# A change to a kernel

A Trainium2 kernel in raw Bass. Each change is traced through the code before it is run; then its result is given, and at the end why.

## The inputs

From the reference program:

~~~python
D_MODEL = 1024
BATCH = 1
SEQ = 512
DEPTH = 2
N_MIXERS = 2
N_A = (DEPTH + 1) // 2
N_B = DEPTH // 2
A_HEADS = 16
A_KV_HEADS = 4
A_GROUP = A_HEADS // A_KV_HEADS
A_HEAD_DIM = 64
A_QKV = A_HEADS * A_HEAD_DIM + 2 * A_KV_HEADS * A_HEAD_DIM
WINDOW = 128
BLK = 128
B_HEADS = 16
Q_LORA = 384
KV_LORA = 256
NOPE_DIM = 64
ROPE_DIM = 32
V_DIM = 64
B_IN = Q_LORA + KV_LORA + ROPE_DIM
ROPE_THETA = 10000.0
D_FF = int(math.ceil(8 * D_MODEL / 3 / 256) * 256)
EPS = 1e-6
NEG = -1e30
kernel_name = "hybrid_swa_sink_alibi_mla_swiglu_encoder"
_drawn_inputs = setup_inputs
def setup_inputs(seed: int = 0) -> dict:
    key = jax.random.key(seed)
    ks = jax.random.split(key, 20)
    def w(k, shape, fan_in):
        return jax.random.normal(k, shape, jnp.float32) * (fan_in ** -0.5)
    def gain(k, shape):
        return 1.0 + 0.02 * jax.random.normal(k, shape, jnp.float32)
    x = jax.random.normal(ks[0], (BATCH, SEQ, D_MODEL), jnp.float32)
    offset = jax.random.randint(ks[1], (BATCH, 1), 0, 1024, dtype=jnp.int32)
    positions = offset + jnp.arange(SEQ, dtype=jnp.int32)[None, :]
    return {
        "x": x,
        "positions": positions,
        "norm_mix": gain(ks[2], (DEPTH, D_MODEL)),
        "norm_ffn": gain(ks[3], (DEPTH, D_MODEL)),
        "a_w_qkv": w(ks[4], (N_A, D_MODEL, A_QKV), D_MODEL),
        "a_sink": 0.5 * jax.random.normal(ks[5], (N_A, A_HEADS), jnp.float32),
        "a_w_o": w(ks[6], (N_A, A_HEADS * A_HEAD_DIM, D_MODEL), A_HEADS * A_HEAD_DIM),
        "b_w_in": w(ks[7], (N_B, D_MODEL, B_IN), D_MODEL),
        "b_g_q": gain(ks[8], (N_B, Q_LORA)),
        "b_g_kv": gain(ks[9], (N_B, KV_LORA)),
        "b_w_uq": w(ks[10], (N_B, Q_LORA, B_HEADS * (NOPE_DIM + ROPE_DIM)), Q_LORA),
        "b_w_ukv": w(ks[11], (N_B, KV_LORA, B_HEADS * (NOPE_DIM + V_DIM)), KV_LORA),
        "b_w_o": w(ks[12], (N_B, B_HEADS * V_DIM, D_MODEL), B_HEADS * V_DIM),
        "ffn_w_gu": w(ks[13], (DEPTH, D_MODEL, 2 * D_FF), D_MODEL),
        "ffn_w_down": w(ks[14], (DEPTH, D_FF, D_MODEL), D_FF),
        "final_norm": gain(ks[15], (D_MODEL,)),
    }
def setup_inputs(seed=0):
    import zlib
    import numpy as np
    out = dict(_drawn_inputs(seed))
    spreads = {}
    factors = {'norm_mix': 5.948,
     'norm_ffn': 2.866,
     'a_sink': 5.193,
     'b_g_q': 8.0,
     'b_g_kv': 8.0,
     'final_norm': 2.86}
    for name, (base, spread) in spreads.items():
        noise = np.random.default_rng([zlib.crc32(name.encode()), seed]).standard_normal(out[name].shape)
        drawn = base * np.exp(spread * noise) if base else spread * noise
        out[name] = __import__('jax').numpy.asarray(drawn.astype(out[name].dtype))
    for name, factor in factors.items():
        out[name] = (out[name] * factor).astype(out[name].dtype)
    return out
~~~

## The kernel

This version passes the check below. Parts that the changes do not touch are left out, as marked.

~~~python
from contextlib import ExitStack
import numpy as np
import concourse.bass as bass
from concourse import mybir
F32 = mybir.dt.float32
F32R = mybir.dt.float32r
I32 = mybir.dt.int32
ALU = mybir.AluOpType
ACT = mybir.ActivationFunctionType
AX_X = mybir.AxisListType.X
P = 128
D = 1024
# ... lines 13 to 20 left out
QL, KVL, ROPE, NOPE = 384, 256, 32, 64
B_IN = QL + KVL + ROPE
QK = NOPE + ROPE
DFF = 2816
FB = DFF // P
HALF = FB // 2
EPS = 1e-6
MASKED = -1e36
SLOT = HALF * P
SA = 1 + 3 * P
C_K, C_V, C_Q, C_WOA = 0, 2, 4, 10
C_FFN0 = C_WOA + KD
C_HALF = 2 * HALF + KD
C_LAT = C_FFN0 + 2 * C_HALF
C_B = C_LAT + 4
C_WOB = C_B + 2 * GROUPS
C_FFN1 = C_WOB + KD
C_END = C_FFN1 + 2 * C_HALF
W_COLS = KD * P
W_DOWN = HALF * P
W_LAT = 2 * B_IN
W_UQ = QL // P * HG * QK
W_UKV = KVL // P * HG * 2 * HD
U_K, U_WOA = 0, 2
U_FFN0 = U_WOA + KD
U_B = U_FFN0 + 2 * C_HALF
U_WOB = U_B + 4 * GROUPS
U_FFN1 = U_WOB + KD
T_A = KD
A_KB = [(0, 2), (0, 3), (1, 3), (2, 2)]
A_T0 = [0, 2, 5, 8]
A_TG = 10
A_BLOCKS = GROUPS * NT
A_SCORE_BANKS = (0, 1, 2, 7)
def a_keys(b):
    return A_KB[b % NT]
# ... lines 57 to 63 stand in the diff
B_PROJ_Q = [[0, 1, 2, 3], [8, 9, 10, 11], [14, 16, 18, 19], [22, 24, 26, 27]]
B_PROJ_K = [[4, 6], [12, 13], [20, 21], [28, 29]]
B_PROJ_V = [[5, 7], [15, 17], [23, 25], [30, 31]]
B_FREED = [(1, 1), (1, 2), (1, 3), (1, 4), (0, 1), (0, 2), (0, 3), (0, 4), (1, 5), (1, 6), (1, 7), (1, 8), (0, 5), (0, 6), (1, 9), (0, 7), (1, 10), (0, 8), (1, 11), (1, 12), (0, 9), (0, 10), (1, 13), (0, 11), (1, 14), (0, 12), (1, 15), (1, 16), (0, 13), (0, 14), (0, 15), (0, 16)]
O_NORM0, O_A = 0, 1
O_NORM1 = O_A + 4 * GROUPS
O_B = O_NORM1 + 1
O_NORM3 = O_B + 2 * GROUPS
S_A = 16
S_B = S_A + 16 * GROUPS
INV_FREQ = np.float32(10000.0) ** (-np.arange(16, dtype=np.float32) * np.float32(2.0) / np.float32(32))
ROUND = 12582912.0
SLOPES = [float(np.float32(2.0 ** (-8.0 * (i + 1) / HEADS))) for i in range(HEADS)]
TAB_STEPS = 21
LRS_KV, LRS_Q = 6, 7
def two_pi_parts():
    rest, parts = 2.0 * np.pi, []
    for _ in range(4):
        m, e = np.frexp(rest)
        part = float(np.ldexp(np.floor(m * 2048.0), int(e) - 11))
        parts.append(part)
        rest -= part
    return parts
def build(nc, x, positions, norm_mix, norm_ffn, a_w_qkv, a_sink, a_w_o, b_w_in, b_g_q, b_g_kv,
          b_w_uq, b_w_ukv, b_w_o, ffn_w_gu, ffn_w_down, final_norm, out):
    ctx = ExitStack()
    with ctx:
        place = {"at": (nc.sbuf_base + 63) // 64 * 64}
        top = nc.sbuf_usable_end
        def tile_at(name, shape, dtype, offset):
            size = 4 * int(np.prod(shape[1:]))
            assert offset + size <= top, (name, offset + size, top)
            return nc.alloc_sbuf_tensor_at(name, shape, dtype, offset=offset), offset + (size + 31) // 32 * 32
# ... lines 97 to 117 left out
        ident = tile("ident", [P, P])
# ... lines 119 to 123 left out
        g_q = tile("g_q", [P, QL // P])
        g_kv = tile("g_kv", [P, KVL // P])
# ... lines 126 to 132 left out
        cos_n = tile("cos_n", [P, NT, ROPE])
        sin_n = tile("sin_n", [P, NT, ROPE])
# ... lines 135 to 144 left out
                ("av", [P, NT, GROUPS, 2 * HD], F32R), ("oa_tmp", [P, 2 * P], F32), ("oa_sum", [P, 2 * P], F32)])
        near = [tile_at(f"near{qb}", [P, 3 * P], F32, scratch + scratch_size + qb * 4 * SLOT + 4 * W_COLS)[0]
                for qb in range(NT)]
        (k_f,) = region(scratch + 36 * 1024, [("k_f", [P, 2, T], F32)])
        q_raw0, q_raw1, q_hi0, q_hi1, q_lo0, q_lo1 = region(scratch + 49184, [
            ("q_raw0", [P, W_COLS], F32), ("q_raw1", [P, W_COLS], F32),
            ("q_hi0", [P, W_COLS], F32R), ("q_hi1", [P, W_COLS], F32R),
            ("q_lo0", [P, W_COLS], F32R), ("q_lo1", [P, W_COLS], F32R)])
        q01_raw, q01_hi, q01_lo = (q_raw0, q_raw1), (q_hi0, q_hi1), (q_lo0, q_lo1)
        pos_k, pos_q, dist_i = region(ot_start + 16 * 1024, [
            ("pos_k", [P, T], I32), ("pos_q", [P, NT], I32), ("dist_i", [P, NT, 3 * P], I32)])
        pos_r, pos_f, inv_f, ang, turns, turns_hi, half_sin = region(scratch + 44 * 1024, [
            ("pos_r", [P, NT], I32), ("pos_f", [P, NT], F32), ("inv_f", [P, 16], F32), ("ang", [P, NT, 16], F32),
            ("turns", [P, NT, 16], F32), ("turns_hi", [P, NT, 16], F32), ("half_sin", [P, NT, 16], F32)])
        f_hi, f_lo, gate_t, gate_s, hid = region(ot_start, [
            ("f_hi", [P, HALF, T], F32R), ("f_lo", [P, HALF, T], F32R),
            ("gate_t", [P, T], F32), ("gate_s", [P, T], F32), ("hid", [P, T], F32)])
        sq1, ss1, h_fin, g_fin = region(scratch + 48 * 1024, [
            ("sq1", [P, 2, T], F32), ("ss1", [P, T], F32),
            ("h_fin", [P, 2, T], F32), ("g_fin", [P, KD, P], F32)])
        (out_n,) = region(x_start, [("out_n", [P, NT, D], F32)])
        bq_hi, bq_lo, bk_hi, bk_lo = region(x_start, [
            ("bq_hi", [P, HG, T], F32R), ("bq_lo", [P, HG, T], F32R),
            ("bk_hi", [P, HG, T], F32R), ("bk_lo", [P, HG, T], F32R)])
        cq_hi, cq_lo, ckv_hi, ckv_lo, q_n, bv, o_tmp, o_sum, s_b, bpt_hi, bpt_lo, rope_a = region(scratch, [
            ("cq_hi", [P, QL // P, T], F32R), ("cq_lo", [P, QL // P, T], F32R),
            ("ckv_hi", [P, KVL // P, T], F32R), ("ckv_lo", [P, KVL // P, T], F32R),
            ("q_n", [P, NT, HG * QK], F32),
            ("bv", [P, NT, HG, 2 * HD], F32R), ("o_tmp", [P, T], F32), ("o_sum", [P, T], F32),
            ("s_b", [P, 2, HG, T], F32),
            ("bpt_hi", [P, 2, NT, T], F32R), ("bpt_lo", [P, 2, NT, T], F32R),
            ("rope_a", [P, T], F32)])
        krope_t = ss1
# ... lines 178 to 184 stand in the diff
        x_in = [sem(f"x_in{i}") for i in range(NT)]
        gain_in = sem("gain_in")
        small_in = sem("small_in")
        pos_in = sem("pos_in")
        near_in = sem("near_in")
        oa_read = sem("oa_read")
        oa_rounded = sem("oa_rounded")
        q01_in = [sem("q0_in"), sem("q1_in")]
        q01_hi_ready = sem("q01_hi_ready")
        q01_ready = sem("q01_ready")
        q01_used = sem("q01_used")
        k_f_ready = sem("k_f_ready")
        k_hi_half = sem("k_hi_half")
        k_lo_half = sem("k_lo_half")
        ks_ready = sem("ks_ready")
        kx_in = sem("kx_in")
        v_done = sem("v_done")
        a_read = sem("a_read")
        q_tmp_ready = sem("q_tmp_ready")
        gfin_in = sem("gfin_in")
        w_in = [sem(f"w_in{i}") for i in range(2)]
        w_hi_ready = sem("w_hi_ready")
        w_ready = sem("w_ready")
        w_used = sem("w_used")
        pool_consts = sem("pool_consts")
        vec_consts = sem("vec_consts")
        q_gain_ready = sem("q_gain_ready")
        near_p = sem("near_p")
        near_v = sem("near_v")
        tab_v = sem("tab_v")
        tab_a = sem("tab_a")
        proj_done = sem("proj_done")
        proj_free = sem("proj_free")
        q_out_ready = sem("q_out_ready")
        pt_done = sem("pt_done")
        pt_hi_ready = sem("pt_hi_ready")
        pt_free = sem("pt_free")
        s_done = sem("s_done")
        o_done = sem("o_done")
        o_hi_ready = sem("o_hi_ready")
        o_free = sem("o_free")
        o_read = sem("o_read")
        o_rounded = sem("o_rounded")
        x_sq_ready = sem("x_sq_ready")
        h_act = sem("h_act")
        x_hi_ready = sem("x_hi_ready")
        x_ready = sem("x_ready")
        sq_ready = sem("sq_ready")
        ss_ready = sem("ss_ready")
        st_done = sem("st_done")
        ms_ready = sem("ms_ready")
        rms_n = sem("rms_n")
        rs_step = sem("rs_step")
        rs_n_ready = sem("rs_n_ready")
        rs_spread = sem("rs_spread")
        q_hi_ready = sem("q_hi_ready")
        q_ready = sem("q_ready")
        kp_hi_ready = sem("kp_hi_ready")
        v_hi_ready = sem("v_hi_ready")
        v_ready = sem("v_ready")
        sinkcol_ready = sem("sinkcol_ready")
        max_ready = sem("max_ready")
        exp_ready = sem("exp_ready")
        rsum_ready = sem("rsum_ready")
        p_ready = sem("p_ready")
        lat_done = sem("lat_done")
        lat_q_ready = sem("lat_q_ready")
        lat_kv_ready = sem("lat_kv_ready")
        lsq_ready = sem("lsq_ready")
        kv_sq_ready = sem("kv_sq_ready")
        lrms_ready = sem("lrms_ready")
# ... lines 256 to 261 stand in the diff
        silu_ready = sem("silu_ready")
        silu_rs_ready = sem("silu_rs_ready")
        f_hi_ready = sem("f_hi_ready")
        f_ready = sem("f_ready")
        out_ready = [sem("out_ready_v"), sem("out_ready_a")]
        out_sent = sem("out_sent")
        def wait(eng, s, value):
            eng.wait_ge(s, value)
            if not isinstance(value, int):
                eng.nop(nofuse=True)
        def wait_on(eng, s, value):
            eng.wait_ge(s, value)
        def f(ap):
            return ap.bitcast(F32)
        def raw_part(s, cols, kv):
            w = w_raw[s][:, 0:cols]
            return w if not kv else w.rearrange("p (b c d) -> p b c d", c=2, d=HD)
        def split_part(w, s, cols, kv):
            w = w[s][:, 0:cols]
            return w if not kv else w.rearrange("p (c b d) -> p b c d", c=2, d=HD)
        class Norm:
            def __init__(self, number, gain, block_sem, block_base, tiles, sums, o_index):
                self.number, self.gain, self.base = number, gain, KD * number
                self.block_sem, self.block_base = block_sem, block_base
                self.sq, self.ss = tiles
                self.sums, self.o_index = sums, o_index
        K_ORDER = [6, 7, 4, 5, 0, 1, 2, 3]
        K_HALVES = (slice(W_COLS // 2, W_COLS), slice(0, W_COLS // 2))
        later = (sq1, ss1)
        U_DOWN0 = U_FFN0 + C_HALF + 2 * HALF
        U_DOWN1 = U_FFN1 + C_HALF + 2 * HALF
        norms = [
            Norm(0, 0, None, None, (None, None), sums_n[:], O_NORM0),
# ... lines 295 to 304 left out
        uq_v = b_w_uq[0].rearrange("(k p) (g n) -> p k g n", p=P, n=HG * QK)
# ... lines 306 to 308 left out
        def _(sp):
# ... lines 310 to 363 left out
            for i in range(4):
                load(C_LAT // 2 + i // 2, i % 2, in_v[:, 2 * i:2 * i + 2, :], B_IN)
            with sp.Fori(0, GROUPS) as g:
                load(C_B // 2 + g, 0, uq_v[:, :, g, :], HG * QK)
# ... lines 368 to 379 left out
        def _(pool):
# ... lines 381 to 396 left out
            pool.memset(ident[:], 0.0).then_inc(pool_consts, 1)
            pool.wait_ge(pool_consts, 1)
            pool.affine_select(out=ident[:], in_=ident[:], compare_op=ALU.not_equal, fill=1.0, base=0,
# ... lines 400 to 515 left out
                    if second:
                        w_split_hi(c2 + j + 1, 1, cols)
                    wait(pool, silu_ready, j0 + j + 1)
                    pool.tensor_tensor(gate_s[:], gate_s[:], rs_t[:], ALU.mult).then_inc(silu_rs_ready, 1)
                    if not (first or second):
                        w_split_hi(c2 + j + 1, 1, cols)
                hidden(0, W_COLS, first=half == 0)
                hidden(1, W_COLS, second=half == 0)
                with pool.Fori(2, HALF - 1) as j:
                    hidden(j, W_COLS)
                hidden(HALF - 1, W_DOWN)
                def pair(i, cols, first=False):
                    for s in range(2):
                        if cols:
                            w_split_hi(c2 + HALF + 1 + i, s, cols)
                        if n is not None:
                            sum_squares(n, 2 * i + s, s, first=first and s == 0)
                pair(0, W_DOWN, first=True)
                with pool.Fori(1, KD // 2 - 1) as i:
                    pair(i, W_DOWN)
                pair(KD // 2 - 1, next_cols)
            wo_phase(norms[1], C_WOA)
            ffn_half(0, 0, None, W_COLS)
            pool.wait_ge(pos_in, 16)
            for i in range(ROPE // 2):
                pool.memset(inv_f[:, i:i + 1], float(INV_FREQ[i])).then_inc(pool_consts, 1)
            ffn_half(0, 1, norms[2], W_LAT)
            w_split_hi(C_LAT // 2 + 1, 0, W_LAT)
            w_split_hi(C_LAT // 2 + 1, 1, W_LAT)
            w_split_hi(C_B // 2, 0, W_UQ)
            w_split_hi(C_B // 2, 1, W_UKV, kv=True)
            pool.wait_ge(lrs_step, LRS_KV)
            for t in range(NT):
# ... lines 549 to 555 stand in the diff
                    .then_inc(krope_pool, 1)
            for hd in (2, 3):
                pool.wait_ge(krope_pool, hd - 1)
                pool.tensor_tensor(bk_lo[NOPE:QK, hd, :], krope_t[NOPE:QK, :], f(bk_hi[NOPE:QK, hd, :]),
                                   ALU.subtract).then_inc(krope_pool, 1)
            pool.wait_ge(krope_pool, 4)
            def normalise(hd, qb):
                u = HG * hd + qb
                pool.wait_ge(rsum_ready, 16 * GROUPS + u + 1)
                view = s_b[:, hd % 2, qb, :]
                pool.tensor_scalar(view, view, stat[:, 2, u % 8:u % 8 + 1], 1.0, ALU.mult, ALU.mult) \
                    .then_inc(p_ready, 1)
            def b_w_hi(g, s):
                cols = W_COLS if g == GROUPS else (W_UQ, W_UKV)[s]
                w_split_hi(C_B // 2 + g, s, cols, kv=cols == W_UKV and g < GROUPS)
            def o_split(pair):
                pool.wait_ge(o_read, 2 * pair + 2)
                pool.tensor_scalar(ot_hi[:, pair, :], o_sum[:], 1.0, 1.0, ALU.mult, ALU.mult).then_inc(o_rounded, 1)
                pool.wait_ge(o_rounded, pair + 1)
                pool.tensor_tensor(ot_lo[:, pair, :], o_sum[:], f(ot_hi[:, pair, :]), ALU.subtract).then_inc(o_free, 1)
            def b_w_rest(g, s):
                c2 = C_B // 2 + g
                cols = W_COLS if g == GROUPS else (W_UQ, W_UKV)[s]
                kv = s == 1 and g < GROUPS
                pool.wait_ge(w_hi_ready, 2 * c2 + s + 1)
                pool.wait_ge(w_ready, 2 * c2 + s)
                pool.tensor_tensor(split_part(w_lo, s, cols, kv), raw_part(s, cols, kv), f(split_part(w_hi, s, cols, kv)),
                                   ALU.subtract).then_inc(w_ready, 1)
            b_w_hi(1, 0)
            normalise(0, 0)
            b_w_rest(1, 0)
            normalise(0, 1)
            normalise(0, 2)
# ... lines 589 to 650 left out
        def _(act):
            def split_x(n, m, b, src=None):
                src = h[:, m, :] if src is None else src
                wait(act, n.block_sem, n.block_base + m + 1)
                if n.gain is not None:
                    act.activation(x_hi[:, m, :], src, ACT.Copy, scale=gains[:, n.gain, m, :]) \
# ... lines 657 to 668 left out
            def x_high(pos):
                act.wait_ge(pt_done, pos + 1)
                act.activation(x_hi[:, K_ORDER[pos], :], banks[K_ORDER[pos]][:], ACT.Copy,
                               scale=gains[:, 0, K_ORDER[pos], :]).then_inc(x_hi_ready, 1)
            def take_h(m):
                act.wait_ge(x_ready, K_ORDER.index(m) + 1)
                act.activation(h[:, m, :], banks[m][:], ACT.Copy).then_inc(h_act, 1)
            def q01_high(i):
                act.wait_ge(q01_in[i], 16)
                act.activation(q01_hi[i][:], q01_raw[i][:], ACT.Copy).then_inc(q01_hi_ready, 1)
# ... lines 679 to 706 left out
            for m in range(2):
                act.wait_ge(k_f_ready, m + 1)
                act.activation(ks_hi[:, m, :], k_f[:, m, :], ACT.Copy).then_inc(kp_hi_ready, GROUPS)
            def a_q_hi(m):
# ... lines 711 to 713 left out
                act.activation(aq_hi[:, m // 2 % 2, m % 2, :], q_tmp[:, m % 2, :], ACT.Copy).then_inc(q_hi_ready, 1)
            def a_v_hi(t):
# ... lines 716 to 720 left out
                act.activation(av[:, t, :, 0:HD], bank.rearrange("p (g d) -> p g d", g=GROUPS), ACT.Copy,
# ... lines 722 to 730 left out
            def a_pt_hi(b, i):
                unit = a_unit(b, i)
                act.wait_ge(pt_done, unit + 1)
                if i == 0 and b >= 2:
                    act.wait_ge(o_done, b - 1)
                act.activation(apt_hi[:, b % 2, i, :], banks[3 + unit % 2][:], ACT.Copy).then_inc(pt_hi_ready, 1)
            def a_w_hi(c2, s):
# ... lines 738 to 740 left out
                act.activation(w_hi[s][:, 0:W_COLS], w_raw[s][:, 0:W_COLS], ACT.Copy).then_inc(w_hi_ready, 1)
            def a_o_shift(b):
# ... lines 743 to 745 left out
                act.activation(oa_tmp[0:HD, :], banks[5][HD:P, 0:2 * P], ACT.Copy)
                act.activation(oa_tmp[HD:P, :], banks[5][0:HD, 2 * P:4 * P], ACT.Copy).then_inc(o_hi_ready, 1)
            oa_sum_q = oa_sum[:].rearrange("p (a q) -> p a q", a=2)
            def a_o_hi(b):
                act.wait_ge(oa_read, b + 1)
                act.activation(ot_hi_q[:, b // NT, :, b % NT, :], oa_sum_q, ACT.Copy).then_inc(oa_rounded, 1)
# ... lines 752 to 822 left out
            def ffn_half(layer, half, n):
                u0 = (U_FFN0, U_FFN1)[layer] + half * C_HALF
                j0 = (2 * layer + half) * HALF
                with act.Fori(0, HALF) as j:
# ... lines 827 to 829 left out
                    act.activation(f_hi[:, j, :], hid[:], ACT.Copy).then_inc(f_hi_ready, 1)
# ... lines 831 to 840 left out
            def lat_copy(t):
# ... lines 842 to 845 left out
                act.activation(lat[:, t, 0:QL], banks[2 * t][:, 0:QL], ACT.Copy).then_inc(lat_q_ready, 1)
            def lat_square(t):
# ... lines 848 to 850 left out
                act.activation(lat_sq[:], lat[:, t, 0:QL], ACT.Square, scale=QL ** -0.5,
                               accum_out=lat_stat[:, 0, t:t + 1]).then_inc(lsq_ready, 1)
            def b_pt_hi(unit, src, dst, scale):
                wait(act, pt_done, unit + 1)
                act.activation(dst, src, ACT.Copy, scale=scale).then_inc(pt_hi_ready, 1)
            def cq_high(half):
                for b in range(QL // P):
                    u = half * 3 + b
                    b_pt_hi(T_BPRE + u, lat_banks[u][:, 0:T // 2], cq_hi[:, b, half * T // 2:(half + 1) * T // 2],
# ... lines 860 to 871 left out
            act.activation(lat_stat[:, 1, :], lat_stat[:, 0, :], ACT.Sqrt).then_inc(lrms_ready, 1)
            cq_high(1)
            act.wait_ge(lsq_ready, NT)
            act.activation(lat_sq[:, 0:8], lat_sq[:, 0:8], ACT.Exp, scale=0.0)
            def b_q_out(g, t):
                if t == 0 and g:
                    act.wait_ge(pt_done, T_B + B_Q[g - 1][3] + 1)
                u = B_PROJ_Q[g][t]
                act.wait_ge(proj_done, u + 1)
                src = banks[6 + u % 2] if g else first_q_banks[t]
                act.activation(q_n[:, t, :], src[:, 0:HG * QK], ACT.Copy,
                               scale=q_scale[:, t:t + 1]).then_inc(q_out_ready, 1)
            def b_k_hi(g, i):
                u = B_PROJ_K[g][i]
                act.wait_ge(proj_done, u + 1)
                for b in range(2):
                    act.activation(bk_hi[0:NOPE, 2 * i + b, :], banks[6 + u % 2][b * HD:(b + 1) * HD, :], ACT.Copy) \
                        .then_inc(kp_hi_ready, 1)
            def b_q_hi(g, hd):
                u = T_B + B_Q[g][hd]
                act.wait_ge(pt_done, u + 1)
                act.activation(bq_hi[0:QK, hd, :], banks[3 + u % 2][0:QK, :], ACT.Copy).then_inc(pt_hi_ready, 1)
            bv_v = bv[:].rearrange("p t n d -> p (t n d)").rearrange("p (x c d) -> p x c d", c=4, d=HD)
            def b_v_hi(g, i):
                if i == 0:
                    act.wait_ge(o_done, 4 * GROUPS + HG * g)
                u = B_PROJ_V[g][i]
                act.wait_ge(proj_done, u + 1)
                act.activation(bv_v[:, 4 * i:4 * i + 4, ::3, :],
                               banks[6 + u % 2][:].rearrange("p (t s d) -> p t s d", t=4, s=2), ACT.Copy) \
                    .then_inc(v_hi_ready, 1)
            act.wait_ge(lrs_step, LRS_Q)
            for t in range(NT):
# ... lines 905 to 912 stand in the diff
                u = HG * hd + qb
                if hd >= 2 and qb == 0:
                    act.wait_ge(pt_done, T_B + B_T[hd - 2][3] + 1)
                act.wait_ge(max_ready, u + 1)
                act.activation(s_b[:, hd % 2, qb, :], banks[u % 3][:], ACT.Exp, bias=stat[:, 0, u % 8:u % 8 + 1],
                               accum_out=stat[:, 1, u % 8:u % 8 + 1]).then_inc(exp_ready, 1)
            def pt_hi(hd, i):
                u = T_B + B_T[hd][i]
                act.wait_ge(pt_done, u + 1)
                act.activation(bpt_hi[:, hd % 2, i, :], banks[3 + u % 2][:], ACT.Copy).then_inc(pt_hi_ready, 1)
            def o_shift(hd):
                act.wait_ge(o_done, 4 * GROUPS + hd + 1)
                if hd >= 2:
                    act.wait_ge(o_read, hd - 1)
                here, there = (slice(hd % 2 * HD, (hd % 2 + 1) * HD), slice((1 - hd % 2) * HD, (2 - hd % 2) * HD))
                act.activation(o_tmp[here, :], banks[5][there, :], ACT.Copy).then_inc(o_hi_ready, 1)
            def o_hi(pair):
                act.wait_ge(o_read, 2 * pair + 2)
                act.activation(ot_hi[:, pair, :], o_sum[:], ACT.Copy).then_inc(o_rounded, 1)
            b_q_hi(0, 0)
            b_k_hi(0, 0)
            b_q_hi(0, 1)
            b_v_hi(0, 0)
            b_q_hi(0, 2)
            krope_copy(1)
            expo(0, 0)
            expo(0, 1)
            expo(0, 2)
            b_k_hi(0, 1)
            b_v_hi(0, 1)
            expo(0, 3)
            b_q_hi(0, 3)
            for g in range(GROUPS):
# ... lines 946 to 1056 left out
            act.wait_ge(pt_free, T_FIN + KD)
            for t in (1, 3):
                act.activation(out_n[:, t, :], out_n[:, t, :], ACT.Copy, scale=rs_n[:, 2 * t:2 * t + 1]) \
                    .then_inc(out_ready[1], 1)
        @block.tensor
        def _(pe):
# ... lines 1063 to 1099 left out
            def spread(n):
# ... lines 1101 to 1103 left out
                for t in range(NT):
                    last = pe.transpose(banks[5][:, t * P:(t + 1) * P],
                                        rs_n[:, 2 * t:2 * t + 1].to_broadcast([P, P]), ident[:])
# ... lines 1107 to 1120 left out
            for t in range(NT):
                pe.wait_ge(x_in[t], 16)
                for m in K_ORDER:
                    last = pe.transpose(banks[m][:, t * P:(t + 1) * P], x_n[:, t, m * P:(m + 1) * P], ident[:])
                    if t == NT - 1:
                        last.then_inc(pt_done, 1)
            pe.wait_ge(h_act, 1)
            pe.wait_ge(x_ready, 1)
            for i in range(8):
                pe.matmul(banks[6][:, 0:P], ident[:], ident[:], start=True, stop=True)
# ... lines 1131 to 1189 left out
            def a_turn(b, i):
# ... lines 1191 to 1193 left out
                else:
                    pe.wait_ge(pt_free, unit - 1)
                for j, hd in enumerate((0, 2, 1, 3)):
                    if i == 0 and j != 2:
                        pe.wait_ge(p_ready, 4 * b + hd + 1)
                    last = pe.transpose(banks[3 + unit % 2][:, j * P:(j + 1) * P],
                                        s_a[:, b % 2, hd, 1 + i * P:1 + (i + 1) * P], ident[:])
                last.then_inc(pt_done, 1)
            def a_values(b, i):
                k0, nk = a_keys(b)
                pe.wait_ge(pt_free, a_unit(b, i) + 1)
# ... lines 1205 to 1314 left out
            def ffn_half(layer, half, n, fin=None):
# ... lines 1316 to 1348 left out
                def turn(m0, s):
                    pe.wait_ge(proj_free, U_DOWN1 + m0 + s + 1)
                    pe.wait_ge(pt_free, T_FIN + m0 + s - 1)
                    for t in range(NT):
                        last = pe.transpose(banks[3 + s][:, t * P:(t + 1) * P], h_fin[:, s, t * P:(t + 1) * P], ident[:])
                    last.then_inc(pt_done, 1)
# ... lines 1355 to 1371 left out
            def lat_turn(bank, b, ts):
                for i, t in enumerate(ts):
                    last = pe.transpose(bank[:, i * P:(i + 1) * P], lat[:, t, b * P:(b + 1) * P], ident[:])
                last.then_inc(pt_done, 1)
            def cq_turn(half):
                for b in range(QL // P):
                    lat_turn(lat_banks[half * 3 + b], b, (2 * half, 2 * half + 1))
            for c in range(4):
                pe.wait_ge(w_ready, C_LAT + c + 1)
                for t in range(NT):
# ... lines 1382 to 1386 left out
                    for kk in range(2):
                        k = 2 * c + kk
                        if t == 0:
                            pe.wait_ge(x_ready, norms[2].base + k + 1)
                        wh, wl = w_block(c % 2, B_IN, kk)
                        xh, xl = x_hi[:, k, t * P:(t + 1) * P], x_lo[:, k, t * P:(t + 1) * P]
                        for half, (a, b) in enumerate(((0, QL), (QL, B_IN))):
                            last = product(banks[2 * t + half][:, 0:b - a], xh, xl, wh[:, a:b], wl[:, a:b],
                                           k == 0, k == KD - 1)
                    if c == 3 and t < NT - 1:
                        last.then_inc(lat_done, 1)
                    if c == 3 and t == 2:
                        pe.wait_ge(lat_q_ready, 2)
                        pe.wait_ge(lat_kv_ready, 2)
                        pe.wait_ge(ms_ready, 3)
                        cq_turn(0)
                last.then_inc(w_used, 1)
            def proj_bank(u):
                if u >= 2:
                    by_act, count = B_FREED[u - 2]
                    pe.wait_ge(q_out_ready if by_act else proj_free, count if by_act else U_B + count)
                return banks[6 + u % 2]
            def b_q(g, t, mark=False):
                if t == 0:
                    pe.wait_ge(w_ready, C_B + 2 * g + 1)
                u = B_PROJ_Q[g][t]
                bank = proj_bank(u) if g else first_q_banks[t]
                for k in range(QL // P):
                    if g == 0 and t % 2 == 0:
                        pe.wait_ge(pt_free, T_BPRE + 3 * (t // 2) + k + 1)
                    wh, wl = w_block(0, HG * QK, k)
                    ch, cl = cq_hi[:, k, t * P:(t + 1) * P], cq_lo[:, k, t * P:(t + 1) * P]
                    last = product(bank[:, 0:HG * QK], ch, cl, wh, wl, k == 0, k == QL // P - 1, mark and k == 0)
                last.then_inc(proj_done, 1)
            def b_k(g, i, mark=False):
                if i == 0:
                    pe.wait_ge(w_ready, C_B + 2 * g + 2)
                bank = proj_bank(B_PROJ_K[g][i])
                for k in range(KVL // P):
                    wh, wl = (w[1][:, k * HG * HD + i * P:k * HG * HD + (i + 1) * P] for w in (w_hi, w_lo))
                    last = product(bank[:], wh, wl, ckv_hi[:, k, :], ckv_lo[:, k, :], k == 0, k == KVL // P - 1,
                                   mark and k == 0)
                last.then_inc(proj_done, 1)
            def b_v(g, i, mark=False):
                bank = proj_bank(B_PROJ_V[g][i])
                for t in (2 * i, 2 * i + 1):
                    o = bank[:, t % 2 * HG * HD:(t % 2 + 1) * HG * HD]
                    for k in range(KVL // P):
                        wh, wl = (w[1][:, W_UKV // 2 + k * HG * HD:W_UKV // 2 + (k + 1) * HG * HD]
                                  for w in (w_hi, w_lo))
                        ch, cl = ckv_hi[:, k, t * P:(t + 1) * P], ckv_lo[:, k, t * P:(t + 1) * P]
                        last = product(o, ch, cl, wh, wl, k == 0, k == KVL // P - 1, mark and k == 0 and t == 2 * i)
                last.then_inc(proj_done, 1)
            def b_turn_q(g, hd, mark=False):
# ... lines 1441 to 1447 stand in the diff
                    if mark and t == 0:
                        last.then_inc(w_used, 1)
                last.then_inc(pt_done, 1)
            b_q(0, 0)
            pe.wait_ge(lat_q_ready, NT)
            pe.wait_ge(lat_kv_ready, NT)
            cq_turn(1)
            b_q(0, 1)
# ... lines 1456 to 1476 stand in the diff
                        pe.wait_ge(krope_pool, 4)
                u = HG * hd + qb
                pe.wait_ge(exp_ready, S_B - S_A + (u - 2 if u >= 3 else 0))
                q = (slice(0, QK), n, slice(qb * P, (qb + 1) * P))
                k = (slice(0, QK), n, slice(None))
                product(banks[u % 3][:], bq_hi[q], bq_lo[q], bk_hi[k], bk_lo[k], True, True, mark).then_inc(s_done, 1)
            def transposes(hd, i, mark=False):
                u = T_B + B_T[hd][i]
                pe.wait_ge(pt_free, u - 1)
                for qb in range(NT):
                    if i == 0:
                        pe.wait_ge(p_ready, 16 * GROUPS + HG * hd + qb + 1)
                    last = pe.transpose(banks[3 + u % 2][:, qb * P:(qb + 1) * P],
                                        s_b[:, hd % 2, qb, i * P:(i + 1) * P], ident[:])
                    if mark and qb == 0:
                        last.then_inc(w_used, 1)
                last.then_inc(pt_done, 1)
            def values(hd, i, mark=False):
                g, n = divmod(hd, HG)
                pe.wait_ge(pt_free, T_B + B_T[hd][i] + 1)
                if i == 0 and n == 0:
                    pe.wait_ge(proj_free, U_B + B_FREED[B_PROJ_V[g][1]][1])
                if i == 0:
                    if hd:
                        pe.wait_ge(o_read, hd)
                    else:
                        pe.wait_ge(o_free, O_B)
                first = pe.matmul(banks[5][:], bv[:, i, n, :], bpt_lo[:, n % 2, i, :], start=i == 0, stop=False)
                if mark:
                    first.then_inc(w_used, 1)
                last = pe.matmul(banks[5][:], bv[:, i, n, :], bpt_hi[:, n % 2, i, :], start=False, stop=i == NT - 1)
                if i == NT - 1:
# ... lines 1509 to 1669 left out
        def _(dve):
# ... lines 1671 to 1744 left out
            dve.nop().then_inc(pt_free, KD)
# ... lines 1746 to 1803 left out
            def a_pt_lo(b, i):
                unit = a_unit(b, i)
                dve.wait_ge(pt_hi_ready, unit - T_A + 1)
                dve.tensor_tensor(apt_lo[:, b % 2, i, :], banks[3 + unit % 2][:], f(apt_hi[:, b % 2, i, :]),
                                  ALU.subtract).then_inc(pt_free, 1)
# ... lines 1809 to 1916 left out
            def ffn_half(layer, half, n, next_cols, mid=None):
# ... lines 1918 to 1948 left out
                def turned(m, s):
                    wait(dve, pt_done, T_FIN + m + 1)
                    dve.tensor_tensor(out_n_v[:, :, m, :], banks[3 + s][:].rearrange("p (t n) -> p t n", t=NT),
                                      g_fin[:, m, :].unsqueeze(1).to_broadcast([P, NT, P]), ALU.mult) \
                        .then_inc(pt_free, 1)
                final = n is not None and n.gain is None
                def pair(i, cols):
                    for s in range(2):
                        m = 2 * i + s
                        if final and not (isinstance(i, int) and i == 0):
                            wait(dve, pt_done, T_FIN + m - 1)
# ... lines 1960 to 1979 left out
            def angles():
                dve.wait_ge(pool_consts, 2 + ROPE // 2)
# ... lines 1982 to 2011 left out
            def kv_squares(t):
                dve.wait_ge(lat_kv_ready, t + 1)
                view = lat[:, t, QL:QL + KVL]
                dve.tensor_tensor_reduce((rope_a, rope_b)[t // 2][:, t % 2 * KVL:(t % 2 + 1) * KVL], view, view,
                                         1.0 / KVL, 0.0, ALU.mult, ALU.add, lat_stat[:, 0, NT + t:NT + t + 1]) \
                    .then_inc(kv_sq_ready, 1)
            def lat_copy(t):
# ... lines 2019 to 2022 left out
                dve.tensor_copy(lat[:, t, QL:B_IN], banks[2 * t + 1][:, 0:B_IN - QL]).then_inc(lat_kv_ready, 1)
            def b_pt_lo(unit, src, dst, hi, gain):
                wait(dve, pt_hi_ready, unit - T_A + 1)
                dve.scalar_tensor_tensor(dst, src, gain, f(hi), ALU.mult, ALU.subtract).then_inc(pt_free, 1)
            def cq_low(half):
                for b in range(QL // P):
                    u = half * 3 + b
                    cols = slice(half * T // 2, (half + 1) * T // 2)
                    b_pt_lo(T_BPRE + u, lat_banks[u][:, 0:T // 2], cq_lo[:, b, cols], cq_hi[:, b, cols], g_q[:, b:b + 1])
# ... lines 2032 to 2040 left out
            def rotate(view, cos_v, sin_v, a, b, base):
                dve.tensor_tensor(a, view, cos_v, ALU.mult).then_inc(rope_v, 1)
                dve.tensor_tensor(b[..., 0:16], view[..., 16:32], sin_v[..., 0:16], ALU.mult).then_inc(rope_v, 1)
                dve.tensor_tensor(b[..., 16:32], view[..., 0:16], sin_v[..., 16:32], ALU.mult).then_inc(rope_v, 1)
                wait(dve, rope_v, base + 3)
                dve.tensor_tensor(view, a, b, ALU.add).then_inc(rope_v, 1)
# ... lines 2047 to 2063 left out
            lrs(dve.tensor_scalar(q_scale[:], lat_stat[:, 2, 0:NT], QK ** -0.5, None, ALU.mult))
# ... lines 2065 to 2068 left out
            krope = lat[:, :, QL + KVL:B_IN]
            lrs(dve.tensor_tensor(krope, krope, rs_n[:, ::2].unsqueeze(2).to_broadcast([P, NT, ROPE]), ALU.mult))
            dve.wait_ge(tab_v, TAB_STEPS + 4)
            rotate(krope, cos_n[:], sin_n[:],
                   rope_a[:, 0:NT * ROPE].rearrange("p (t d) -> p t d", t=NT),
                   rope_b[:, 0:NT * ROPE].rearrange("p (t d) -> p t d", t=NT), 0)
            def b_rotate_q(g, half):
                dve.wait_ge(q_out_ready, 4 * g + 2 * half + 2)
                ts = slice(2 * half, 2 * half + 2)
                view = q_n[:].rearrange("p t (h d) -> p t h d", h=HG)[:, ts, :, NOPE:QK]
                shape = [P, 2, HG, ROPE]
                rotate(view, cos_n[:, ts, :].unsqueeze(2).to_broadcast(shape),
                       sin_n[:, ts, :].unsqueeze(2).to_broadcast(shape),
                       rope_a[:].rearrange("p (t h d) -> p t h d", t=NT, h=HG)[:, ts],
                       rope_b[:].rearrange("p (t h d) -> p t h d", t=NT, h=HG)[:, ts], 8 * g + 4 * half + 4)
            def b_k_lo(g, i):
                bank = banks[6 + B_PROJ_K[g][i] % 2]
                for b in range(2):
                    dve.wait_ge(kp_hi_ready, 2 * GROUPS + 4 * g + 2 * i + b + 1)
                    ins = dve.tensor_tensor(bk_lo[0:NOPE, 2 * i + b, :], bank[b * HD:(b + 1) * HD, :],
                                            f(bk_hi[0:NOPE, 2 * i + b, :]), ALU.subtract)
                    if b:
                        ins.then_inc(proj_free, 1)
            def b_q_lo(g, hd):
                u = T_B + B_Q[g][hd]
                dve.wait_ge(pt_hi_ready, u - T_A + 1)
                dve.tensor_tensor(bq_lo[0:QK, hd, :], banks[3 + u % 2][0:QK, :], f(bq_hi[0:QK, hd, :]),
                                  ALU.subtract).then_inc(pt_free, 1)
            bv_v = bv[:].rearrange("p t n d -> p (t n d)").rearrange("p (x c d) -> p x c d", c=4, d=HD)
            def b_v_lo(g, i):
                wait(dve, v_hi_ready, GROUPS + 2 * g + i + 1)
                dve.tensor_tensor(bv_v[:, 4 * i:4 * i + 4, 1:3, :],
                                  banks[6 + B_PROJ_V[g][i] % 2][:].rearrange("p (t s d) -> p t s d", t=4, s=2),
                                  f(bv_v[:, 4 * i:4 * i + 4, ::3, :]), ALU.subtract).then_inc(proj_free, 1)
            dve.wait_ge(rope_v, 4)
            b_rotate_q(0, 0)
# ... lines 2105 to 2119 stand in the diff
                dve.wait_ge(s_done, 16 * GROUPS + u + 1)
                dve.tensor_reduce(stat[:, 0, u % 8:u % 8 + 1], banks[u % 3][:], AX_X, ALU.max, negate=True) \
                    .then_inc(max_ready, 1)
            def inv(hd, qb):
                invert_sum(16 * GROUPS + HG * hd + qb + 1, HG * hd + qb)
            def pt_lo(hd, i):
                u = T_B + B_T[hd][i]
                dve.wait_ge(pt_hi_ready, u - T_A + 1)
                dve.tensor_tensor(bpt_lo[:, hd % 2, i, :], banks[3 + u % 2][:], f(bpt_hi[:, hd % 2, i, :]),
                                  ALU.subtract).then_inc(pt_free, 1)
            def o_add(hd):
                dve.wait_ge(o_hi_ready, 4 * GROUPS + hd + 1)
                if hd >= 2:
                    dve.wait_ge(o_free, O_B + hd // 2)
                rows = slice(hd % 2 * HD, (hd % 2 + 1) * HD)
                dve.tensor_tensor(o_sum[rows, :], banks[5][rows, :], o_tmp[rows, :], ALU.add).then_inc(o_read, 1)
            def o_lo(pair):
                dve.wait_ge(o_rounded, pair + 1)
                dve.tensor_tensor(ot_lo[:, pair, :], o_sum[:], f(ot_hi[:, pair, :]), ALU.subtract).then_inc(o_free, 1)
            def b_w_lo(g, s, part):
                cols = W_COLS if g == GROUPS else (W_UQ, W_UKV)[s]
                w_half_lo(C_B // 2 + g, s, cols, part, kv=s == 1 and g < GROUPS)
            b_q_lo(0, 0)
            b_k_lo(0, 0)
            b_v_lo(0, 0)
            maximum(0, 0)
            b_q_lo(0, 1)
            maximum(0, 1)
            inv(0, 0)
            maximum(0, 2)
            krope_lo(1)
            inv(0, 1)
            maximum(0, 3)
# ... lines 2153 to 2299 left out
            dve.wait_ge(pt_free, T_FIN + KD)
# ... lines 2301 to 2318 left out
~~~

## The check

Each version is built for the chip and then run in the instruction-level simulator with its race detector on. The run must end, and the outputs must be finite and agree with the reference within bounds. A version can fail by a data race, a semaphore race, a deadlock, NaN or inf, wrong values, a read of memory that it has not written, or a refusal by the build. The simulator fills memory that was never written with NaN and refuses most reads of bytes that still belong to an earlier tile. The race detector takes semaphore waits and drains, with what follows from them, as order. Queue order serves between TensorE's matmuls and transposes, except in the row-tile case below; on another engine it does not order a compute instruction's write after an earlier compute instruction's read, whatever the distance. It also counts as data races, when nothing orders them, two engines on one PSUM bank and 32-partition quadrant, reads included; two matmuls from different row tiles of one tiling mode into one bank and quadrant; and two Pool instructions in which different Q7 cores both read or both write the same 16 partitions, the cores being counted from each operand's start partition. A wait on an engine's compute instruction covers its earlier compute instructions. Most reads of SBUF or PSUM bytes last written under another tensor's name are refused, padding included.

## Change 1, to the kernel above

~~~diff
--- before.py
+++ after.py
@@ -57,7 +57,7 @@
 def a_unit(b, i):
     return KD + A_TG * (b // NT) + A_T0[b % NT] + i
 T_BPRE = T_A + A_TG * GROUPS
-T_B = T_BPRE + 9
+T_B = T_BPRE + 8
 B_T = [[4, 5, 6, 7], [8, 9, 10, 11], [13, 14, 15, 17], [19, 20, 21, 22], [24, 25, 26, 27], [28, 29, 30, 31], [33, 34, 35, 37], [39, 40, 41, 42], [44, 45, 46, 47], [48, 49, 50, 51], [53, 54, 55, 57], [59, 60, 61, 62], [64, 65, 66, 67], [68, 69, 70, 71], [72, 73, 74, 75], [76, 77, 78, 79]]
 B_Q = [[0, 1, 2, 3], [12, 16, 18, 23], [32, 36, 38, 43], [52, 56, 58, 63]]
 T_FIN = T_B + 5 * HG * GROUPS
@@ -178,7 +178,7 @@
         rope_b = rs_t
         lat, lat_sq = region(scratch + 54 * 1024, [("lat", [P, NT, B_IN], F32), ("lat_sq", [P, QL], F32)])
         banks = [ctx.enter_context(nc.psum_tensor(f"bank{i}", [P, T], F32)) for i in range(8)]
-        lat_banks = [banks[b] for b in (0, 1, 2, 3, 4, 5, 3, 4, 5)]
+        lat_banks = [banks[b] for b in (0, 1, 2, 3, 4, 5, 2, 5)]
         first_q_banks = [banks[b] for b in (0, 6, 7, 1)]
         def sem(name):
             return ctx.enter_context(nc.semaphore(name))
@@ -256,6 +256,8 @@
         lrs_step = sem("lrs_step")
         latn_ready = sem("latn_ready")
         rope_v = sem("rope_v")
+        krope_turned = sem("krope_turned")
+        krope_copied = sem("krope_copied")
         krope_hi = sem("krope_hi")
         krope_ready = sem("krope_ready")
         krope_pool = sem("krope_pool")
@@ -549,7 +551,7 @@
                 view = lat[:, t, QL:QL + KVL]
                 pool.tensor_scalar(view, view, lat_stat[:, 2, NT + t:NT + t + 1], 1.0, ALU.mult, ALU.mult) \
                     .then_inc(latn_ready, 1)
-            pool.wait_ge(pt_free, T_BPRE + 9)
+            pool.wait_ge(krope_copied, 1)
             pool.wait_ge(latn_ready, NT)
             for hd in (2, 3):
                 pool.tensor_scalar(bk_hi[NOPE:QK, hd, :], krope_t[NOPE:QK, :], 1.0, 1.0, ALU.mult, ALU.mult) \
@@ -905,8 +907,10 @@
                 b_q_out(0, t)
             for b in range(KVL // P):
                 b_pt_hi(T_BPRE + 6 + b, lat_banks[6 + b][:], ckv_hi[:, b, :], g_kv[:, b:b + 1])
-            act.wait_ge(pt_free, T_BPRE + 9)
-            act.activation(bk_hi[NOPE:QK, 0, :], krope_t[NOPE:QK, :], ACT.Copy).then_inc(pt_hi_ready, 1)
+            act.wait_ge(krope_turned, 1)
+            act.activation(krope_t[NOPE:QK, :], banks[0][0:ROPE, :], ACT.Copy).then_inc(krope_copied, 1)
+            act.wait_ge(krope_copied, 1)
+            act.activation(bk_hi[NOPE:QK, 0, :], krope_t[NOPE:QK, :], ACT.Copy).then_inc(krope_hi, 1)
             def krope_copy(hd):
                 act.activation(bk_hi[NOPE:QK, hd, :], krope_t[NOPE:QK, :], ACT.Copy).then_inc(krope_hi, 1)
             def expo(hd, qb):
@@ -1441,7 +1445,7 @@
                 if hd == 0:
                     pe.wait_ge(rope_v, 8 * g + 12)
                 u = T_B + B_Q[g][hd]
-                pe.wait_ge(pt_free, u - 1)
+                pe.wait_ge(pt_free, u - 1 if g or hd > 1 else T_BPRE + 6)
                 for t in range(NT):
                     last = pe.transpose(banks[3 + u % 2][0:QK, t * P:(t + 1) * P],
                                         q_n[:, t, hd * QK:(hd + 1) * QK], ident[:])
@@ -1456,21 +1460,22 @@
             b_q(0, 2)
             b_q(0, 3)
             pe.wait_ge(latn_ready, NT)
+            pe.wait_ge(pt_free, T_BPRE + 6)
             for b in range(KVL // P):
-                pe.wait_ge(pt_free, T_BPRE + 3 + b + 1)
                 lat_turn(lat_banks[6 + b], QL // P + b, range(NT))
             pe.wait_ge(rope_v, 4)
-            pe.wait_ge(pt_free, T_BPRE + 6)
+            pe.wait_ge(q_out_ready, 1)
             for t in range(NT):
-                last = pe.transpose(banks[5][0:ROPE, t * P:(t + 1) * P], lat[:, t, QL + KVL:B_IN], ident[:])
-            last.then_inc(pt_done, 1)
-            pe.wait_ge(pt_free, T_BPRE + 8)
+                last = pe.transpose(banks[0][0:ROPE, t * P:(t + 1) * P], lat[:, t, QL + KVL:B_IN], ident[:])
+            last.then_inc(krope_turned, 1)
             def scores(hd, qb, mark=False):
                 g, n = divmod(hd, HG)
                 if qb == 0:
                     pe.wait_ge(pt_free, T_B + B_Q[g][n] + 1)
                     if n % 2 == 0:
                         pe.wait_ge(proj_free, U_B + B_FREED[B_PROJ_K[g][n // 2]][1])
+                    if hd == 0:
+                        pe.wait_ge(krope_copied, 1)
                     if g == 0 and n < 2:
                         pe.wait_ge(krope_ready, n + 1)
                     if g == 0 and n == 2:
@@ -2105,15 +2110,10 @@
             b_rotate_q(0, 1)
             for b in range(KVL // P):
                 b_pt_lo(T_BPRE + 6 + b, lat_banks[6 + b][:], ckv_lo[:, b, :], ckv_hi[:, b, :], g_kv[:, b:b + 1])
-            dve.wait_ge(pt_done, T_BPRE + 9)
-            dve.wait_ge(rope_v, 4)
-            dve.tensor_copy(krope_t[NOPE:QK, :], banks[5][0:ROPE, :]).then_inc(pt_free, 1)
             def krope_lo(hd):
-                if hd:
-                    dve.wait_ge(krope_hi, hd)
+                dve.wait_ge(krope_hi, hd + 1)
                 dve.tensor_tensor(bk_lo[NOPE:QK, hd, :], krope_t[NOPE:QK, :], f(bk_hi[NOPE:QK, hd, :]), ALU.subtract) \
                     .then_inc(krope_ready, 1)
-            dve.wait_ge(pt_hi_ready, T_BPRE + 9 - T_A)
             krope_lo(0)
             def maximum(hd, qb):
                 u = HG * hd + qb
~~~

### Trace

1. Hunks in order.
- `T_B = T_BPRE + 8`: every head-phase unit number, and `T_FIN`, drops by one. The parity in `banks[3 + u % 2]` flips.
- `lat_banks` loses its ninth entry; entries 6 and 7 move from banks 3, 4 to banks 2, 5.
- Two new semaphores, `krope_turned` and `krope_copied`.
- Pool waits on `krope_copied` instead of `pt_free`.
- ACT copies `banks[0][0:ROPE, :]` to `krope_t` and counts `bk_hi` head 0 on `krope_hi`.
- `b_turn_q` waits for `T_BPRE + 6` when g = 0 and hd is 0 or 1.
- PE: one wait before the ckv transposes, krope transposes into bank 0, the trailing `pe.wait_ge(pt_free, T_BPRE + 8)` removed, a wait added in `scores`.
- DVE: the krope copy and its waits go; `krope_lo` waits for `hd + 1`.

2. Numbers. With KD = 8 and GROUPS = 4, T_A = 8 and T_BPRE = 48. T_B goes from 57 to 56 and T_FIN from 137 to 136. Units 48 to 53 are cq and 54, 55 are ckv; unit 56 was krope and is now the first q turn. `pt_free` starts at KD, so unit u is free at u + 1.

3. Do the three unit counters still agree? On PE, `lat_turn` counts units 54 and 55 on `pt_done`, krope counts on `krope_turned`, and the next `pt_done` is `b_turn_q(0, 0)`, unit 56. ACT's `pt_hi_ready` loses the krope increment, and DVE's `pt_free` loses the krope copy. All three drop by exactly one, so the numbering is consistent.

4. Banks of the ckv turns. Bank 2 was read for unit 50 and bank 5 for unit 53. `pe.wait_ge(pt_free, T_BPRE + 6)` is 54, so DVE has finished with both, and each DVE step follows ACT's `pt_hi_ready`. The next writers are `scores(0, 2)` on bank 2 and `values(0, 0)` on bank 5. The first score waits for `T_B + 0 + 1` = 57, past unit 55; the values wait for 61. Both banks are safe.

5. Bank 0 for krope. `first_q_banks[0]` is bank 0, written by `b_q(0, 0)` and read by ACT in `b_q_out(0, 0)`, the first increment of `q_out_ready`. `pe.wait_ge(q_out_ready, 1)` orders the transposes after that read. ACT reads bank 0 after `krope_turned`. `scores(0, 0)` writes it after `krope_copied` reaches 1. No collision there.

6. Is the new ACT operand legal and its memory free? It goes from PSUM partitions 0 to 31 to SBUF partitions 64 to 95, fp32, both on quadrant starts; `o_shift` makes similar moves. `krope_t` is `ss1`; the write covers all 512 columns of rows 64 to 95, the rows read later. Earlier PE reads of `ss1` precede `krope_turned` on that queue. The bytes also lie under `s_b[:, 1, 3, :]`: s_b starts at 38 KiB, and that piece is at 52 KiB, where `ss1` begins. `expo(1, 3)` needs head-1 scores, which need `krope_ready` 2, so ACT's and DVE's reads are done. Pool's reads of `krope_t` come before its `normalise(0, 0)`; the rest of that chain is partly left out and the change does not lengthen it.

7. krope semaphores. ACT waits for `krope_copied` before its own dependent read, as a same-engine read-after-write needs. `krope_hi` is 1 after head 0 and 2 after `krope_copy(1)`; `krope_lo(0)` and `krope_lo(1)` wait for 1 and 2. Pool's reads follow `krope_copied`. This path closes.

8. The q turns. With T_B = 56, hd 0 uses bank 3 and hd 1 bank 4. Their last users were cq units 51 and 52, free by 54. Head 2 waits for 57, so unit 56 has left bank 3; head 3 waits for 58. At the far end unit T_B + 79 = 135 is in bank 4, and `values(15, 3)` waits for 136. Parity holds throughout.

9. The removed PE wait at 56: what else did it protect? `b_k` and `b_v` read `ckv_hi[:, k, ...]` and `ckv_lo[:, k, ...]`. ACT's `b_pt_hi` writes the first; DVE's `b_pt_lo` writes the second, counting `pt_free` to 55 and 56. Formerly PE passed `pt_free` 56 before any of them.

10. Which waits remain before `b_k(0, 0)`? Its body has `pe.wait_ge(w_ready, C_B + 2 * g + 2)`. `proj_bank(4)` gives `B_FREED[2]` = (1, 3), that is `q_out_ready` at 3. ACT performs all four `b_q_out` calls before its ckv copies, so a count of 3 says nothing of ckv.

11. Does `w_ready` cover it? After DVE's ckv `b_pt_lo` loop, the printed lines run to `krope_lo(0)` and `b_q_lo(0, 0)` with no weight split between, so no DVE increment on weight block C_B + 1 falls between the ckv writes and that point. Pool's printed split of that weight block is a hi split only and does not wait for DVE's ckv `pt_free`. The line that makes this particular increment is left out.

12. Does `b_turn_q` cover it? `b_turn_q(0, 0)` waits for `rope_v` 12, that is 4 for krope plus 8 for two q rotations. DVE runs both rotations before `b_pt_lo` on ckv, so 12 can be seen with `ckv_lo` unwritten. Its `pt_free` wait is now 54, also before ckv; the former `u - 1` was 56. The second turn likewise waits for 54 only. The first PE waits that reach 56 are `b_turn_q(0, 2)`, at 57, and `scores(0, 0)`, at 57.

13. Can `b_k(0, 0)` come after one of those? `scores(0, 0)` needs `bk_hi` from it, so not that one. The PE call order is in left-out lines. ACT consumes in the order `b_q_hi(0, 0)`, `b_k_hi(0, 0)`, `b_q_hi(0, 1)`, `b_v_hi(0, 0)`, `b_q_hi(0, 2)`, which suggests that `b_k(0, 0)` is issued before the third q turn. In that order nothing makes PE's reads of `ckv_lo` follow DVE's writes. The krope path adds no cover: `krope_turned` is PE's own, and PE awaits `krope_copied` only in `scores`.

14. Weighing. Bank reuse, unit counts and krope handoffs hold, and no cycle of waits appears. The fault is the lost order between the ckv writes and `b_k(0, 0)`: four transposes separate the `rope_v` wait from the matmuls, while DVE still has two 512-column operations to do. The race detector should report this whatever the timing; a stale read under an older name could surface beside it. The remaining doubt is the unseen PE order. The forecast is a data race on `ckv_hi`/`ckv_lo`.

Verdict before the run: it fails with a data race (chance of passing: 23 in 100).

### Result

The version failed with a data race.

~~~text
RaceCondition: Single-core race (core 0)
READ(ckv_hi_129) without proper synchronization with prior op WRITE(ckv_hi_129) which is Activation instruction #282, but this READ is only synchronized with Activation instructions through #281.
Prior Instruction I-2243 : ACT Activation wait:S[pt_done]>=55 out=[dt.float32r@ckv_hi_129_set:[[1024, 128], [1, 512]]] in=[dt.float32@bank2_set:[[512, 128], [1, 512]], 0, dt.float32@g_kv_67_set:[[2, 128], [1, 1]], 0] func=ActivationFunctionType.Copy  update:S[pt_hi_ready]++1
Current Instruction I-5046 :  PE Matmult wait:S[q_out_ready]>=3 out=[dt.float32@bank6_set:[[512, 128], [1, 512]]] in=[dt.float32r@ckv_hi_129_set:[[1024, 128], [1, 512]], dt.float32r@w_lo1_59_set:[[1408, 128], [1, 128]]] start_tensor_calc=True stop_tensor_calc=False tile_size=(128, 128) tile_position=(0, 0) 
~~~

## Trying a fix

Steps 9 to 13 found this. Matmult I-5046 is likely `b_k(0, 0)` in bank 6, held by `q_out_ready` 3; ACT #282, I-2243, writes `ckv_hi` later. A repair can supply `pt_free` 56; placed in `b_k`, it leaves free what is issued before `b_k(0, 0)`.

~~~diff
--- before.py
+++ after.py
@@ -1426,4 +1426,6 @@
                 if i == 0:
                     pe.wait_ge(w_ready, C_B + 2 * g + 2)
+                    if g == 0:
+                        pe.wait_ge(pt_free, T_BPRE + 8)
                 bank = proj_bank(B_PROJ_K[g][i])
                 for k in range(KVL // P):
~~~

DVE's 56th count ends its second ckv subtraction, which itself waits for ACT's second ckv copy, so both tensors are complete before `b_k(0, 0)`. Unit numbers put `b_v(0, 0)` after it on the same queue. No cycle arises: both ckv turns and all first-group q products are already issued. The remaining risk is a second race in left-out lines, perhaps around the bytes of `krope_t`, hidden by the first; a pass is likely. Chance of passing: 84 in 100.

The patched version passed the check.

The pass confirms that `pt_free` at `T_BPRE + 8` suffices for `b_k` and for what follows it on PE; the patched version was not run on a chip. It cures the fault. That `b_v(0, 0)` follows `b_k(0, 0)` was likely, its call being in left-out lines. The first half's products now await the second half too. Restoring the wait after the krope transposes would also order them, but hold the first two q turns. The patch leaves free only the q turns issued before `b_k(0, 0)`. The PE calls are left out; ACT takes `b_k_hi(0, 0)` before `b_q_hi(0, 1)`, which suggests that the second q turn comes after the new wait and is held as well.

## Why change 1 failed

The rule comes from the check: semaphore waits and drains, with what follows from them, must place a read after the write it depends on. In the passing kernel the deleted PE wait for `T_BPRE + 8` gave that order for ckv, though it stood among the krope lines.

A chip could be harmed: the Trainium skill's architecture overview says engines synchronize only through semaphores, so PE may multiply stale `ckv_hi`.

The trace in hindsight. The forecast was right. Steps 9, 10 and 12 decided it: the removed wait at 56, then the remaining waits, each shown not to reach ckv. Step 11, on `w_ready`, and step 13, on PE call order, rested on left-out lines, as did the four-transpose gap in step 14. The message settles the doubts of steps 11 and 13 for the reported read; it does not show the gap. Step 13 dwelt on `ckv_lo`; the reported pair is `ckv_hi`, which step 9 also named and step 14 forecast. `ckv_lo` is likely unordered too in the failing version, though the message does not name it. The patched version closes both with the wait at 56.

To carry over. When a handoff moves to its own semaphore and an old wait is deleted, list every later read or write on that queue that the old count also covered, and find for each a remaining wait that reaches, directly or through other waits, the access it must follow.
